# A change to a kernel

A Trainium2 kernel in raw Bass. Each change is traced through the code before it is run; then its result is given, and at the end why.

## The inputs

From the reference program:

~~~python
D_MODEL = 1024
BATCH = 1
SEQ = 128
DEPTH = 2
DEC_BATCH = 1
DEC_SEQ = 256
PAST_LEN = 128
GRID_W = 64
N_EVEN = (DEPTH + 1) // 2
N_ODD = DEPTH // 2
CONV_DIM = 512
CONV_K = 3
POOL_WINDOWS = (2, 4, 8, 16)
N_POOL = 4
POOL_DIM = 512
POOL_GROUP = POOL_DIM // N_POOL
EVEN_IN = 3 * CONV_DIM + POOL_DIM
EVEN_MIX = CONV_DIM + POOL_DIM
N_HEADS = 8
QK_NOPE = 128
QK_ROPE = 64
QK_HEAD = QK_NOPE + QK_ROPE
V_DIM = 128
Q_RANK = 384
KV_RANK = 256
ROPE_THETA = 10000.0
Q_BLOCK = 128
FNET_GROUPS = 4
FNET_GROUP_DIM = 64
FNET_DIM = FNET_GROUPS * FNET_GROUP_DIM
ODD_IN = Q_RANK + KV_RANK + QK_ROPE + FNET_DIM
ODD_MIX = N_HEADS * V_DIM + FNET_DIM
D_FF = 2816
N_EXPERTS = 8
TOP_K = 2
D_FF_EXPERT = 1792
ALPHA = (2 * DEPTH) ** 0.25
BETA = (8 * DEPTH) ** -0.25
LN_EPS = 1e-5
RMS_EPS = 1e-6
kernel_name = "hybrid_diffusion_prefix_trunk_step"
~~~

The reference program's inputs, by name, type and shape:

~~~text
x_prompt: float32 [1, 128, 1024]
x_sample: float32 [1, 256, 1024]
cache_ckv: float32 [1, 1, 128, 256]
cache_kpe: float32 [1, 1, 128, 64]
c: float32 [1, 1024]
c_ctx: float32 [1024]
ada_w: float32 [2, 1024, 6144]
ada_b: float32 [2, 6144]
ln_g: float32 [2, 2, 1024]
ln_b: float32 [2, 2, 1024]
ev_w_in: float32 [1, 1024, 2048]
ev_conv_w: float32 [1, 3, 512]
ev_pool_w: float32 [1, 4, 128, 128]
ev_pool_scale: float32 [1, 512]
ev_w_out: float32 [1, 1024, 1024]
ffn_w_gate: float32 [1, 1024, 2816]
ffn_w_up: float32 [1, 1024, 2816]
ffn_w_down: float32 [1, 2816, 1024]
od_w_in: float32 [1, 1024, 960]
od_q_norm: float32 [1, 384]
od_kv_norm: float32 [1, 256]
od_w_q_b: float32 [1, 384, 1536]
od_w_kv_b: float32 [1, 256, 2048]
od_fnet_w: float32 [1, 256, 256]
od_w_out: float32 [1, 1280, 1024]
moe_router: float32 [1, 1024, 8]
moe_w_gate: float32 [1, 8, 1024, 1792]
moe_w_up: float32 [1, 8, 1024, 1792]
moe_w_down: float32 [1, 8, 1792, 1024]
~~~

## The kernel

This version passes the check below. Parts that the changes do not touch are left out, as marked.

~~~python
from contextlib import ExitStack
import numpy as np
import concourse.bass as bass
from concourse import mybir
F32 = mybir.dt.float32
F32R = mybir.dt.float32r
I32 = mybir.dt.int32
ALU = mybir.AluOpType
ACT = mybir.ActivationFunctionType
AX = mybir.AxisListType
P = 128
D = 1024
KD = D // P
SEQ, DEC, PAST = 128, 256, 128
TOK = SEQ + DEC
NG = TOK // P
DEPTH = 2
# ... lines 18 to 34 left out
SLOT = 6144
PANEL = SLOT // KD
NPANEL = 6 * D // PANEL
UCOL = 256
# ... lines 39 to 45 stand in the diff
    for name, a in parts:
        out[name] = (at, a.shape[1])
        at += a.shape[1]
    return out, np.ascontiguousarray(np.concatenate([a for _, a in parts], 1).astype(np.float32))
def base_constants():
    n = np.arange(P)
    row = lambda v: np.tile(np.asarray(v, np.float32)[None, :], (P, 1))
    cand = [(e, r) for e in range(NE) for r in (1, 2)]
    return columns([
        ("ident", np.eye(P)),
        ("iota", row(n)),
        ("before", (n[:, None] < n[None, :]).astype(np.float32)),
        ("ones", np.ones((P, P))),
        ("expert", row(np.tile(np.arange(NE), NG))),
        ("item", row(np.arange(TABLE))),
        ("cand_code", row([e + NE * r for e, r in cand])),
# ... lines 62 to 67 stand in the diff
    half = ROPE // 2
    inv = 10000.0 ** (-np.arange(0, half, 2) / half)
    ar, ac = (t // GRID_W)[:, None] * inv, (t % GRID_W)[:, None] * inv
    ang = np.concatenate([ar, ar, ac, ac], -1)
    rot = np.zeros((ROPE, ROPE))
# ... lines 73 to 77 left out
    two = lambda m: np.kron(np.eye(2), m)
    dft = lambda n: 2 * np.pi * (np.outer(np.arange(n), np.arange(n)) % n) / n
    pos = lambda n: np.concatenate([np.cos(dft(n)), np.sin(dft(n))], 1) / np.sqrt(n * FGD)
    long = pos(DEC).reshape(DEC // P, P, 2 * DEC).transpose(1, 0, 2).reshape(P, -1)
    return columns([
        ("cos", np.tile(np.cos(ang).T, (2, 1))),
# ... lines 84 to 91 left out
        at = 0
# ... lines 93 to 103 left out
        n, at = self.n, self.n % RING
# ... lines 105 to 110 left out
class Ring:
    def __init__(self):
        self.landed, self.used, self.units = [0] * 4, [0] * 4, {}
    def unit(self, name, slot, dmas):
        before = self.used[slot]
        self.landed[slot] += 16 * dmas
        self.used[slot] += 1
        self.units[name] = (slot, self.landed[slot], before)
class Chain:
    def __init__(self, eng, sem):
        self.eng, self.sem, self.n = eng, sem, 0
    def __call__(self, ins):
        ins.then_inc(self.sem, 1)
        self.n = self.n + 1
# ... lines 125 to 134 stand in the diff
        r.unit(("ada", n), at, 1)
    before_ff = list(r.used)
    for name, at in ((("ada", 12), 1), (("odin", 0), 2), (("odin", 1), 3), (("ada", 13), 0)):
        r.unit(name, at, 1)
    pair = (list(r.landed), list(r.used))
    for i in range(NH // 2):
        r.unit(("pair", i), 3, PAIR_DMAS)
    for name, at in ((("odout", 0), 1), (("odout", 1), 2), (("ada", 15), 3), (("ada", 14), 1)):
        r.unit(name, at, 1)
# ... lines 144 to 147 left out
RING = 6
PIECE = 1024
PAIR_DMAS = 3 + 3 + 2 + 2
def build(nc, x_prompt, x_sample, cache_ckv, cache_kpe, c, c_ctx, ada_w, ada_b, ln_g, ln_b, ev_w_in, ev_conv_w,
# ... lines 152 to 155 left out
    with ctx:
        def sb(name, shape, dt=F32):
            return ctx.enter_context(nc.sbuf_tensor("sb_" + name, shape, dt))
# ... lines 159 to 161 left out
        WR = sb("ring", [P, 4, SLOT])
# ... lines 163 to 166 left out
        X = sb("x", [P, NG, D])
        HT = sb("ht", [P, KD, TOK])
        GB = sb("gate_rows", [P, 2, D])
        LG = sb("ln_gain", [P, D])
        LB = sb("ln_bias", [P, D])
        T = sb("temp", [P, D])
        CST = sb("constants", [P, BASE_ROWS.shape[1]])
        MT = sb("mod_cols", [P, DEPTH, 6 * KD, 2])
        ROWS = sb("rows", [NROWS, P])
# ... lines 176 to 183 stand in the diff
        SM = sb("small", [P, 160])
        TAB = sb("item_table", [1, 1 + 2 * TABLE], I32)
        SCR = sb("scratch", [P, SCRATCH])
        scratch_at = nc.sbuf_base - 4 * SCRATCH
        PS = ctx.enter_context(nc.psum_tensor("ps", [P, 8, 512], F32))
        def cst(name, rows=P):
            at, n = BASE[name]
            return CST[0:rows, at:at + n]
        ident = cst("ident")
        def carve(*parts):
# ... lines 194 to 197 left out
            assert at <= SCRATCH, at
            return out
        ZW, UW = SEQ + DEC + 4, SEQ + DEC + 32
        UX, UB, Z, UP, ICNT, SA, SBB, CV, MIX, PW = carve(
            4 * TOK, 4 * TOK, 4 * ZW, 4 * UW, 4 * TOK, UW, UW, ZW, 8 * TOK, 4 * P)
        r4 = lambda a, n: a.rearrange("p (a n) -> p a n", a=n)
        UX, UB, Z, UP, ICNT, MIX, PW = (r4(a, n) for a, n in
                                            ((UX, 4), (UB, 4), (Z, 4), (UP, 4), (ICNT, 4), (MIX, 8), (PW, 4)))
        PP = MIX[:, 4:8, :]
# ... lines 207 to 217 left out
        FT = r4(AT[:, 1536:1536 + 2 * TOK], 2)
        cut = np.cumsum([0, 2 * TOK, TOK, 256, 1024, 1024, 2 * TOK, 2 * TOK])
# ... lines 220 to 223 left out
        (HK, _, PM, XT, YACC, PG, ESIL, EH, POSA, GA, MS) = carve(
            NG * D, NG * D, TOK, D, NG * D, TOK, UCOL, UCOL, CODES * NG, CODES * NG, 900)
# ... lines 226 to 228 left out
        XES = AS[:, 0:2 * D].rearrange("p (s n) -> p s n", s=2)
        EHS = AS[:, 2 * D:2 * D + 2 * UCOL].rearrange("p (s n) -> p s n", s=2)
        YS = AS[:, 2 * D + 2 * UCOL:4 * D + 2 * UCOL].rearrange("p (s n) -> p s n", s=2)
# ... lines 232 to 238 stand in the diff
            f3_ps gt pj_ps pj_a pj_d qrot_ps qp_ready s_ps nmax e_done p_ready pt_ps pt_ready o_ps o_ready
            lgt_ps lgt_sb lg_ps hkt_ps hk hk_lo dx_ps dx_sb d_ready ex_ready m_ready pos_ps tab_ready pos_ready
            gu_ps esil eh t_ps yd ysb y_lo x_last pg_ready ptt_ps pt_sb cb_ps cb_done mp_ready disp_ps xe_done
# ... lines 242 to 248 stand in the diff
         f1_ps, fa, f2_ps, ft, f3_ps, gt, pj_ps, pj_a, pj_d, qrot_ps, qp_ready, s_ps, nmax, e_done, p_ready, pt_ps,
         pt_ready, o_ps, o_ready, lgt_ps, lgt_sb, lg_ps, hkt_ps, hk, hk_lo, dx_ps, dx_sb, d_ready, ex_ready, m_ready, pos_ps, tab_ready, pos_ready,
         gu_ps, esil, eh, t_ps, yd, ysb, y_lo, x_last, pg_ready, ptt_ps, pt_sb, cb_ps, cb_done, mp_ready, disp_ps,
         xe_done, gates_t, gates_out, x_full, hi_done, lo_done, w_used, hx_hi, hx_lo, fh_hi, fh_lo, xe_hi, eht_hi, eht_lo,
# ... lines 253 to 265 left out
        def stream_piece(base_n, base_landed, per_unit, unit, c):
            at = (base_n + c) % RING
            return unit * RING + (base_n + c), at, unit * per_unit[at] + (base_landed[at] + per_unit[at])
        ff_piece = lambda unit, c: stream_piece(ff_n, ff_landed, FF_UNIT_LANDED, unit, c)
        e_piece = lambda unit, c: stream_piece(e_n, e_landed, E_UNIT_LANDED, unit, c)
# ... lines 271 to 278 stand in the diff
        def keys(qt):
            return (0, 1) if qt == 0 else (1, 4)
        def slot(name):
            return WR[:, ring.units[name][0], :]
        def wait_unit(eng, name):
            sl, land, _ = ring.units[name]
            eng.wait_ge(landed[sl], land)
# ... lines 286 to 291 left out
        def _(sp):
            def free(name):
                sl, _, before = ring.units[name]
                if before:
                    sp.wait_ge(used[sl], before)
            def panel(dst, src, n, k, name):
                sp.dma_start(dst[:, 0:k * n].rearrange("p (k n) -> p k n", k=k),
                             src.rearrange("(k p) n -> p k n", p=P)).then_inc(landed[ring.units[name][0]], 16)
# ... lines 300 to 303 left out
            def raw_free(n, more=0):
                if isinstance(n, int) and n < RING:
                    return
                sp.wait_ge(lo_done, n - (RING - 1) + more)
            def gate_up_piece(piece, gate, up, more=0):
# ... lines 309 to 311 left out
                sp.dma_start(dst[:, :, 0:UCOL], gate).then_inc(raw_in[at], 16)
                sp.dma_start(dst[:, :, UCOL:2 * UCOL], up).then_inc(raw_in[at], 16)
            def down_piece(piece, down, free=False):
# ... lines 315 to 317 left out
                sp.dma_start(RAW[:, at, :], down).then_inc(raw_in[at], 16)
# ... lines 319 to 321 left out
            def ff_gate_up(piece, u, c):
                cols = bass.ds(u * UCOL, UCOL)
# ... lines 324 to 326 left out
            def moe_gate_up(piece, e, u, c, more=0):
                one, rows, cols = bass.ds(e, 1), slice(2 * c * P, (2 * c + 2) * P), slice(u * UCOL, (u + 1) * UCOL)
                gate_up_piece(piece, moe_w_gate[0, one, rows, cols].rearrange("e (k p) n -> p (e k) n", p=P),
                              moe_w_up[0, one, rows, cols].rearrange("e (k p) n -> p (e k) n", p=P), more)
            def moe_down(piece, e, f):
                down_piece(piece, moe_w_down[0, bass.ds(e, 1), f * P:(f + 1) * P, :].rearrange("e p n -> p (e n)"),
                           free=f == 0)
# ... lines 334 to 341 left out
            def ada(n):
                l, p = divmod(n, NPANEL)
                if n:
                    load(("ada", n), ada_w[l, :, p * PANEL:(p + 1) * PANEL])
                else:
                    dst = slot(("ada", 0)).rearrange("p (k n) -> p k n", k=KD)
                    src = ada_w[0].rearrange("(k p) n -> p k n", p=P)
                    half = PANEL // 2
                    sp.dma_start(dst[:, :, 0:half], src[:, :, 0:half]).then_inc(half_in, 16)
# ... lines 351 to 363 stand in the diff
                ada(n)
            sp.wait_ge(used[0], ring_before_ff[0])
            for c in range(4):
                ff_gate_up(FF_FIRST[c], 0, c)
            for n in (10, 11):
                ada(n)
            ff_down(FF_FIRST[4], 0, 0)
            with sp.Fori(0, FF_ITERS) as i:
# ... lines 372 to 377 left out
            sp.wait_ge(y_ps, 2 * NG)
            ada(12)
# ... lines 380 to 384 left out
            with sp.Fori(0, NH // 2) as i:
                sp.wait_ge(used[3], i + pair_base[1][3])
# ... lines 387 to 399 left out
            sp.wait_ge(used[0], ring.used[0])
# ... lines 401 to 410 left out
            for g in range(NG):
                sp.wait_ge(x_full, 3 * NG + g + 1) if g < NG - 1 else sp.wait_ge(x_last, 1)
                out = y_prompt[0] if g == 0 else y_sample[0, (g - 1) * P:g * P, :]
                sp.dma_start(out, X[:, g, :]).then_inc(out_done, 16)
            sp.wait_ge(out_done, 16 * NG)
            sp.wait_ge(kv_out, 32)
        @block.gpsimd
        def _(pool):
            ch = Chain(pool, pool_chain)
            def store_gate(n):
                l, j = divmod(n, 2)
                pool.wait_ge(gates_out, n + 1)
                pool.dma_start(gate_rows[l, 2 * j:2 * j + 2, :].rearrange("a (k p) -> k a p", p=P),
                               GS[:, 2 * j:2 * j + 2, :]).then_inc(stored, 16)
            def ln_params(l, j):
                done = 2 * l + j
# ... lines 427 to 433 stand in the diff
            def gain_bias(done):
                pool.wait_ge(lnp_in, 48 * (done + 1))
                for g in range(NG if done < 2 * DEPTH - 1 else NG - 1):
                    pool.wait_ge(ln_x, NG * done + g + 1)
                    if done < 2 * DEPTH - 1:
                        pool.wait_ge(xt_t, 2 * NG * (done + 1) + 2 * g + 2)
                    ch(pool.tensor_tensor(X[:, g, :], X[:, g, :], LG[:, :], ALU.mult))
                    pool.tensor_tensor(X[:, g, :], X[:, g, :], LB[:, :], ALU.add).then_inc(x_full, 1)
# ... lines 442 to 450 stand in the diff
                pool.wait_ge(u_act, g + 1)
                src, width, step, bufs = UP[:, g, :], UW, 1, (SA, SBB)
                while step < win:
                    width -= step
                    dst = bufs[0]
                    ch(pool.tensor_tensor(dst[:, 0:width], src[:, 0:width], src[:, step:step + width], ALU.add))
                    src, bufs, step = dst, (bufs[1], bufs[0]), step * 2
                for tok, at, n in SEGU:
                    lo = at - win // 2
                    ch(pool.tensor_tensor(PP[:, g, tok:tok + n], src[:, lo:lo + n], ICNT[:, g, tok:tok + n], ALU.mult))
                for tok, at, n in SEGU:
                    last = pool.tensor_tensor(PP[:, g, tok:tok + n], PP[:, g, tok:tok + n], UP[:, g, at:at + n], ALU.subtract)
# ... lines 463 to 468 stand in the diff
            pool.dma_start(OC, odd_rows).then_inc(oddc_in, 16)
            pool.dma_start(DC, dft_rows).then_inc(oddc_in, 16)
            pool.dma_start(KVN, od_kv_norm[0].partition_broadcast(P)).then_inc(kvn_in, 16)
            pool.dma_start(FNW, od_fnet_w[0].rearrange("(k p) n -> p k n", p=P)).then_inc(fnw_in, 16)
            pool.dma_start(CK, cache_ckv[0, 0]).then_inc(cache_in, 16)
            for b in range(2):
                pool.dma_start(KDUP[:, 1, b * ROPE:(b + 1) * ROPE], cache_kpe[0, 0]).then_inc(cache_in, 16)
            store_gate(2)
            gain_bias(1)
            ln_params(1, 0)
            for p in range(2 * NG):
                g, b = divmod(p, 2)
# ... lines 481 to 489 left out
            store_gate(3)
            ln_params(1, 1)
            gain_bias(3)
        @block.scalar
        def _(act):
            act.dma_start(ROWS[19:27, :], c_ctx.rearrange("(t p) -> t p", p=P)).then_inc(rows_in, 16)
            act.dma_start(ROWS[27:35, :], latent_cond).then_inc(rows_in, 16)
            act.dma_start(ROWS[0:12, :], ev_conv_w[0].rearrange("k (t p) -> (k t) p", p=P)).then_inc(rows_in, 16)
            act.dma_start(ROWS[12:16, :], ev_pool_scale[0].rearrange("(t p) -> t p", p=P)).then_inc(rows_in, 16)
            act.dma_start(ROWS[16:19, :], od_q_norm[0].rearrange("(t p) -> t p", p=P)).then_inc(rows_in, 16)
            act.dma_start(ROWS[35:67, :], ln_g.rearrange("l j (t p) -> (l j t) p", p=P)).then_inc(rows_in, 16)
# ... lines 501 to 507 stand in the diff
                nc.scalar.activation(SM[:, at + count:at + 2 * count], SM[:, at:at + count], ACT.Sqrt).then_inc(sd_ready, 1)
            def sqrt_ln(n):
                for g in range(NG):
                    sqrt_of(n + g, 2 * g, 1)
            def modulate(st):
                l, j = divmod(st, 2)
                act.wait_ge(mt_ready, st) if st else act.wait_ge(cols_done, MIXER_PANELS)
                for q in (0, 1, 2, 3, 5):
                    g, half = divmod(q, 2)
                    cond = min(g, 1)
                    act.wait_ge(xt_t, 2 * NG * st + q + 1)
                    for b in range(4):
                        k = half * 4 + b
                        last = nc.scalar.activation(HT[:, k, g * P:(g + 1) * P], PS[:, q, b * P:(b + 1) * P], ACT.Identity,
                                                    scale=MT[:, l, (3 * j + 1) * KD + k, cond:cond + 1],
                                                    bias=MT[:, l, 3 * j * KD + k, cond:cond + 1])
                    last.then_inc(ht_a, 1)
            modulate(0)
            for t in range(12):
                act.wait_ge(u_ps, t + 1)
                if t >= 4:
                    dst = (UX, UB)[t // 4 - 1]
                    nc.scalar.copy(dst[:, t % 4, :], PS[:, t % 4, 0:TOK]).then_inc(u_act, 1)
                else:
                    act.wait_ge(z_pad, 2)
                    for tok, at, n in SEGU:
                        last = nc.scalar.copy(UP[:, t % 4, at:at + n], PS[:, t % 4, tok:tok + n])
# ... lines 535 to 541 stand in the diff
            def high(piece, used_up):
                n, at, land = piece
                act.wait_ge(raw_in[at], land)
                if used_up is not None:
                    act.wait_ge(w_used, used_up)
                nc.scalar.copy(WS[:, at, 0, :], RAW[:, at, :]).then_inc(hi_done, 1)
            def ff_hidden(f, b):
                act.wait_ge(g_ps, f + 1)
                nc.scalar.activation(SIL, PS[:, 6, 0:TOK], ACT.Silu).then_inc(sil, 1)
# ... lines 551 to 598 left out
            with act.Fori(0, NH // 2) as i:
                for q in range(3):
                    act.wait_ge(pj_ps, i * 7 + q + 1)
                    nc.scalar.copy(QN[:, q, :] if q < 2 else QP, PS[:, q, 0:TOK]).then_inc(pj_a, 1)
# ... lines 603 to 619 left out
            nc.scalar.copy(LT, PS[0:NE, 0, 0:TOK]).then_inc(lgt_sb, 1)
# ... lines 621 to 664 left out
            y_out(more + 1)
            sqrt_ln(11)
        @block.vector
# ... lines 668 to 673 stand in the diff
            dve.wait_ge(z_pad, 2)
            dve.wait_ge(rows_t, 1)
            V.tensor_copy(COLS[:, :], PS[:, 0, 0:NROWS]).then_inc(cols_ready, 1)
            ch(V.tensor_copy(BCOLS[:, :], PS[:, 0, NROWS:NROWS + DEPTH * 6 * KD]))
            for l in range(DEPTH):
                for j in range(2):
# ... lines 680 to 721 stand in the diff
                ch(V.reciprocal(r, r))
                ch(V.tensor_tensor(w, v, r, ALU.mult))
                ch(V.tensor_tensor(w, w, r, ALU.mult))
                ch(V.tensor_scalar(w, w, -0.5, 1.5, ALU.mult, ALU.add))
                ch(V.tensor_tensor(r, r, w, ALU.mult))
            def layer_norm(st, n_sd, y_of):
                dve.wait_ge(lnp_in, 48 * (st + 1))
                def residual(g):
                    x = X[:, g, :]
                    y = y_of(g)
                    if st:
                        dve.wait_ge(x_full, NG * (st - 1) + g + 1)
                    ch(V.tensor_tensor(T[:, :], y, GB[:, min(g, 1), :], ALU.mult))
                    ch(V.scalar_tensor_tensor(x, x, ALPHA, T[:, :], ALU.mult, ALU.add))
                    for b in range(2):
                        ch(V.bn_stats(SM[:, 16 + 6 * b:22 + 6 * b], X[:, g, b * 512:(b + 1) * 512]))
                    ch(V.bn_aggr(SM[:, 28 + 2 * g:30 + 2 * g], SM[:, 16:28]))
                    V.tensor_scalar(SM[:, 2 * g:2 * g + 1], SM[:, 29 + 2 * g:30 + 2 * g], LN_EPS, None, ALU.add).then_inc(var_ready, 1)
                def normalise(g):
# ... lines 741 to 745 left out
                    if st == 2 * DEPTH - 1 and g == NG - 1:
                        dve.wait_ge(ln_x, NG * st + g + 1)
                        ch(V.tensor_tensor(x, x, LG[:, :], ALU.mult))
                        V.tensor_tensor(x, x, LB[:, :], ALU.add).then_inc(x_last, 1)
# ... lines 750 to 754 left out
            def y_psum(st):
                def y(g):
                    dve.wait_ge(y_ps, NG * st + g + 1)
                    return PS[:, 2 * g:2 * g + 2, :].rearrange("p a n -> p (a n)")
                return y
            def modulate(st):
                l, j = divmod(st, 2)
                dve.wait_ge(mt_ready, st) if st else dve.wait_ge(cols_done, MIXER_PANELS)
                dve.wait_ge(xt_t, 2 * NG * st + 5)
                for k in range(4):
                    last = V.tensor_scalar(HT[:, k, 2 * P:3 * P], PS[:, 4, k * P:(k + 1) * P],
# ... lines 766 to 772 stand in the diff
                for tok, at, n in SEGZ:
                    last = V.tensor_tensor(Z[:, ct, at:at + n], PS[:, ct, tok:tok + n], UX[:, ct, tok:tok + n], ALU.mult)
                last.then_inc(u_dve, 1)
            dve.wait_ge(u_dve, 4)
            for ct in range(4):
                w = ZW - 2
                tap = lambda k: COLS[:, 4 * k + ct:4 * k + ct + 1]
                if ct:
                    dve.wait_ge(mix_conv, ct)
                ch(V.tensor_scalar(CV[:, 0:w], Z[:, ct, 0:w], tap(0), None, ALU.mult))
                ch(V.scalar_tensor_tensor(CV[:, 0:w], Z[:, ct, 1:1 + w], tap(1), CV[:, 0:w], ALU.mult, ALU.add))
                ch(V.scalar_tensor_tensor(CV[:, 0:w], Z[:, ct, 2:2 + w], tap(2), CV[:, 0:w], ALU.mult, ALU.add))
# ... lines 785 to 790 stand in the diff
                    dve.wait_ge(hx_hi, k + 1)
                    V.tensor_tensor(HX[:, 1, k, :], HT[:, k, :], HX[:, 0, k, :].bitcast(F32), ALU.subtract).then_inc(hx_lo, 1)
            ada(range(8, 12), {8: lambda: modulate(1), 10: split_h})
# ... lines 794 to 798 left out
            def ff_hidden(f, b):
# ... lines 800 to 803 left out
                V.tensor_tensor(HF, SIL, PS[:, 7, 0:TOK], ALU.mult).then_inc(ff_h, 1)
# ... lines 805 to 830 left out
            V.tensor_scalar(SM[:, 70:82], T[:, 101:101 + 72:6], LN_EPS, None, ALU.add).then_inc(var_ready, 1)
# ... lines 832 to 836 left out
            dve.wait_ge(kvn_in, 16)
# ... lines 838 to 849 left out
            def rope(x, ps, signal):
                ch(V.tensor_tensor(T[:, 512:768], x, odc("cos"), ALU.mult))
                ch(V.tensor_tensor(T[:, 768:1024], ps, odc("sin"), ALU.mult))
                V.tensor_tensor(x, T[:, 512:768], T[:, 768:1024], ALU.add).then_inc(signal, 1)
            dve.wait_ge(oddc_in, 32)
# ... lines 855 to 862 left out
            for j in range(2):
                dve.wait_ge(f2_ps, j + 1)
                V.tensor_copy(FT[:, j, :], PS[:, 4 + j, 0:TOK]).then_inc(ft, 1)
            for j in range(2):
                dve.wait_ge(f3_ps, j + 1)
                V.tensor_copy(GT[:, j, :], PS[:, j, 0:TOK]).then_inc(gt if j == 0 else o_ready, 1)
            per = 2 + NC6 * 2
            base = ch.n
            with dve.Fori(0, NH // 2) as i:
# ... lines 872 to 879 left out
                for cc in range(NC6 + 4):
                    if cc < NC6:
# ... lines 882 to 885 left out
                        V.tensor_scalar(nm, mx, -SCALE, None, ALU.mult).then_inc(nmax, 1)
                    if 1 <= cc <= NC6:
# ... lines 888 to 892 left out
                        V.tensor_scalar(PB[:, b % 2, 0:n], PB[:, b % 2, 0:n], SM[:, 110 + b % 2:111 + b % 2], None,
                                        ALU.mult).then_inc(p_ready, 1)
# ... lines 895 to 924 left out
            V.tensor_tensor(M, K1, K2, ALU.add).then_inc(m_ready, 1)
# ... lines 926 to 982 left out
            def turned(i):
                dve.wait_ge(ptt_ps, i)
                V.tensor_copy(PT[:, :], PS[:, 6, 0:TOK]).then_inc(pt_sb, 1)
# ... lines 986 to 999 left out
            def item(i, first, j=0):
                for u in range(UNITS_E):
                    v = i * UNITS_E + u
                    dve.wait_ge(esil, v + 1)
                    V.tensor_tensor(EH, ESIL, PS[:, 0, UCOL:2 * UCOL], ALU.mult).then_inc(eh, 1)
# ... lines 1005 to 1042 left out
        def _(pe):
            mm, tr = nc.tensor.matmul, nc.tensor.transpose
            pe.wait_ge(cst_in, 16)
            pe.wait_ge(rows_in, 128)
            nb = DEPTH * 6 * KD
# ... lines 1048 to 1092 stand in the diff
                for q in range(2 * NG):
                    g, half = divmod(q, 2)
                    if half == 0:
                        pe.wait_ge(ln_x, NG * (st - 1) + g + 1) if st else pe.wait_ge(x_in, 32)
                    for b in range(4):
                        k = half * 4 + b
                        last = tr(PS[:, q, b * P:(b + 1) * P], X[:, g, k * P:(k + 1) * P], ident)
                        if (q, b) == (0, 0) and after:
                            release(last, after)
                    last.then_inc(xt_t, 1)
            def h_ready(st):
# ... lines 1104 to 1110 stand in the diff
                if t % 4 == 0:
                    wait_unit(pe, ("evin", t // 4))
                if t >= 4:
                    pe.wait_ge(u_act, t - 3)
# ... lines 1115 to 1131 stand in the diff
                        w = slot(units[k // per])[:, 0:per * D].rearrange("p (k n) -> p k n", k=per)
                        if g == 0:
                            if k % per == 0:
                                wait_unit(pe, units[k // per])
                            ready(k)
                        for h in range(2):
                            last = mm(PS[:, 2 * g + h, :], lhs(k)[:, g * P:(g + 1) * P], w[:, k % per, h * 512:(h + 1) * 512],
                                      start=(k == 0), stop=(k == n - 1))
                            if (k, g, h) == (0, 0, 0) and after:
                                release(last, after)
                        if k == n - 1:
# ... lines 1143 to 1155 stand in the diff
                (lh, ll), (rh, rl) = left, right
                first = mm(out, lh, rh, start=start, stop=False)
                mm(out, lh, rl, start=False, stop=False)
                return first, mm(out, ll, rh, start=False, stop=stop)
            def halves(buf, *at):
                return buf[(slice(None), 0) + at], buf[(slice(None), 1) + at]
            def gate_up_w(piece, k, cols):
                at = (k % 2) * 2 * UCOL
                return tuple(WS[:, piece[1], part, at + cols.start:at + cols.stop] for part in range(2))
            def down_w(piece, h):
                return tuple(WS[:, piece[1], part, h * 512:(h + 1) * 512] for part in range(2))
            def ff_gate_up(f, b, four):
                if not (isinstance(f, int) and f == 0):
                    pe.wait_ge(ff_h, f)
                for j, sig in enumerate((g_ps, up_ps)):
                    for k in range(KD):
# ... lines 1172 to 1175 left out
                        cols = slice(j * UCOL + b * P, j * UCOL + (b + 1) * P)
# ... lines 1177 to 1194 left out
            pe.wait_ge(gates_out, 3)
# ... lines 1196 to 1198 left out
            with pe.Fori(0, FF_ITERS) as i:
                for b in range(2):
                    f = i * 4 + (2 + 2 * b)
                    unit = [ff_piece(i * 2 + b, c) for c in range(RING)]
# ... lines 1203 to 1220 left out
            def latents_turned():
# ... lines 1222 to 1227 left out
                pe.wait_ge(cache_in, 48)
# ... lines 1229 to 1239 left out
            pe.wait_ge(oddc_in, 32)
            pe.wait_ge(odt_a, 6)
            mm(PS[:, 6, 0:DEC], odc("rot"), KPT[:, 2 * P:4 * P], start=True, stop=True).then_inc(rot_ps, 1)
# ... lines 1243 to 1245 left out
            for j in range(2):
                cols = slice(f0 + j * P, f0 + (j + 1) * P)
                mm(PS[:, 2 * j, 0:256], U[:, 0, cols], dft("prompt"), start=True, stop=True).then_inc(f1_ps, 1)
# ... lines 1249 to 1268 left out
            with pe.Fori(0, NH // 2) as i:
# ... lines 1270 to 1289 left out
                mm(PS[:, 7, 0:DEC], odc("rot"), QP[:, P:3 * P], start=True, stop=True).then_inc(qrot_ps, 1)
# ... lines 1291 to 1334 left out
            for q in range(2 * NG):
                if q == 5:
                    pe.wait_ge(gates_out, 4)
# ... lines 1338 to 1471 left out
~~~

## The check

Each version is built for the chip and then run in the instruction-level simulator with its race detector on. The run must end, and the outputs must be finite and agree with the reference within bounds. A version can fail by a data race, a semaphore race, a deadlock, NaN or inf, wrong values, a read of memory that it has not written, or a refusal by the build. The simulator fills memory that was never written with NaN and refuses most reads of bytes that still belong to an earlier tile.

## Change 1, to the kernel above

~~~diff
--- before.py
+++ after.py
@@ -39,7 +39,7 @@
 UNITS_FF = FF // UCOL
 UNITS_E = FFE // UCOL
 CODES = 3 * NE
-SCRATCH = 13600
+SCRATCH = 13504
 TABLE = 16
 def columns(parts):
     at, out = 0, {}
@@ -62,6 +62,7 @@
         ("cand_expert", row([e for e, _ in cand])),
         ("base", row([j if j < NE else 0 for j in range(TABLE)])),
         ("eps", row([LN_EPS])),
+        ("quarters", (n[:, None] % 32 == np.arange(2)[None, :]).astype(np.float32)),
     ])
 def odd_constants():
     t = np.arange(DEC)
@@ -125,10 +126,11 @@
         self.eng.wait_ge(self.sem, self.n)
 def plan():
     r = Ring()
-    for p in range(NPANEL):
-        r.unit(("ada", p), p % 4, 1)
-    for t in range(4):
-        r.unit(("evin", t), t, 1)
+    for p in range(3):
+        r.unit(("ada", p), p, 1)
+    for name, at in ((("evin", 0), 3), (("ada", 3), 0), (("evin", 1), 1), (("ada", 4), 2), (("evin", 2), 3),
+                     (("ada", 5), 0), (("evin", 3), 1), (("ada", 6), 2), (("ada", 7), 3)):
+        r.unit(name, at, 1)
     r.unit(("evout", 0), 0, 1)
     r.unit(("evout", 1), 1, 1)
     for n, at in ((8, 2), (9, 3), (10, 1), (11, 2)):
@@ -176,8 +178,8 @@
         BROWS = sb("mod_bias_rows", [DEPTH * 6 * KD, P])
         COLS = sb("cols", [P, NROWS])
         BCOLS = sb("mod_bias", [P, DEPTH * 6 * KD])
-        SC = sb("silu_cond", [P, KD, 2])
-        STG = sb("mod_stage", [2, 2, PANEL])
+        SC = sb("silu_cond", [P, KD, 32])
+        STG = sb("mod_stage", [P, 2, PANEL])
         GS = sb("gate_stage", [KD, 4, P])
         LT = T[0:NE, 0:TOK]
         ROUT = sb("router", [P, KD, NE])
@@ -232,7 +234,7 @@
         PT = AS[:, 4 * D + 2 * UCOL:4 * D + 2 * UCOL + TOK]
         landed = [sem(f"landed{s}") for s in range(4)]
         used = [sem(f"used{s}") for s in range(4)]
-        names = """cst_in rows_in x_in half_in stored lnp_in pw_in icnt_in oddc_in cache_in kvn_in
+        names = """sc_pad cst_in rows_in x_in half_in stored lnp_in pw_in icnt_in oddc_in cache_in kvn_in
             fnw_in rout_in out_done kv_out rows_t cols_ready sc_ready mm_a mm_b st_a st_b cols_t cols_done mt_ready
             xt_t ht_a ht_d u_ps u_act u_dve z_pad mix_conv pp_ready pm_ps mix_pool y_ps var_ready sd_ready ln_x
             g_ps up_ps sil ff_h odi_ps odu ssq odn kd_ready odt_ps odt_a rot_ps kpt_ready f1_ps fa f2_ps ft
@@ -242,7 +244,7 @@
             gates_t gates_out x_full hi_done lo_done w_used hx_hi hx_lo fh_hi fh_lo xe_hi eht_hi eht_lo
             dve_chain act_chain pool_chain""".split()
         s = {n: sem(n) for n in names}
-        (cst_in, rows_in, x_in, half_in, stored, lnp_in, pw_in, icnt_in, oddc_in, cache_in, kvn_in,
+        (sc_pad, cst_in, rows_in, x_in, half_in, stored, lnp_in, pw_in, icnt_in, oddc_in, cache_in, kvn_in,
          fnw_in, rout_in, out_done, kv_out, rows_t, cols_ready, sc_ready, mm_a, mm_b, st_a, st_b, cols_t, cols_done, mt_ready,
          xt_t, ht_a, ht_d, u_ps, u_act, u_dve, z_pad, mix_conv, pp_ready, pm_ps, mix_pool, y_ps, var_ready, sd_ready,
          ln_x, g_ps, up_ps, sil, ff_h, odi_ps, odu, ssq, odn, kd_ready, odt_ps, odt_a, rot_ps, kpt_ready,
@@ -271,8 +273,8 @@
         ff_used = lambda unit, c: unit * RING + (min(c, 3) + 1 if c < 5 else RING - 1)
         FF_LAST_USED = RING * (UNITS_FF - 1) + 1
         e_used = lambda unit, c: unit * RING + (e_n - RING + c)
-        GATES_AT = {7: (0, 1), 11: (2,), 15: (3,)}
-        FOLDS_AT = {7: (1,), 11: (2,), 14: (3,)}
+        GATES_AT = {11: (2,), 15: (3,)}
+        FOLDS_AT = {11: (2,), 14: (3,)}
         MIXER_PANELS = -(-2 * D // PANEL)
         COMBOS = [(h, qt) for h in range(2) for qt in range(NG)]
         NC6 = len(COMBOS)
@@ -351,13 +353,15 @@
                     sp.dma_start(dst[:, :, half:PANEL], src[:, :, half:PANEL]).then_inc(landed[0], 16)
             sp.dma_start(CST[:, :], base_rows).then_inc(cst_in, 16)
             sp.wait_ge(rows_in, 128)
-            for n in range(NPANEL):
-                ada(n)
-                if n == 1:
-                    sp.dma_start(X[:, 0, :], x_prompt[0]).then_inc(x_in, 16)
-                    sp.dma_start(X[:, 1:NG, :], x_sample[0].rearrange("(g p) d -> p g d", p=P)).then_inc(x_in, 16)
+            ada(0)
+            ada(1)
+            sp.dma_start(X[:, 0, :], x_prompt[0]).then_inc(x_in, 16)
+            sp.dma_start(X[:, 1:NG, :], x_sample[0].rearrange("(g p) d -> p g d", p=P)).then_inc(x_in, 16)
+            ada(2)
             for t in range(4):
                 load(("evin", t), ev_w_in[0, :, EV_ORDER[t] * 512:(EV_ORDER[t] + 1) * 512])
+                ada(3 + t)
+            ada(7)
             for t in range(2):
                 load(("evout", t), ev_w_out[0, (1 - t) * 512:(2 - t) * 512, :])
             for n in (8, 9):
@@ -427,7 +431,7 @@
                 if done:
                     pool.wait_ge(ln_x, NG * done)
                     pool.wait_ge(x_full, NG * done)
-                pool.wait_ge(stored, 16 * max(done + 1, 2))
+                pool.wait_ge(stored, 16 * (done + 1))
                 pool.dma_start(LG[:, :], ln_g[l, j].partition_broadcast(P)).then_inc(lnp_in, 16)
                 pool.dma_start(LB[:, :], ln_b[l, j].partition_broadcast(P)).then_inc(lnp_in, 16)
                 pool.dma_start(GB[:, :, :], gate_rows[l, 2 * j:2 * j + 2, :].partition_broadcast(P)).then_inc(lnp_in, 16)
@@ -442,9 +446,6 @@
             pool.dma_start(PW, ev_pool_w[0].rearrange("g c d -> c g d")).then_inc(pw_in, 16)
             pool.dma_start(ICNT, pool_inv.partition_broadcast(P)).then_inc(icnt_in, 16)
             pool.dma_start(ROUT[:, :, :], moe_router[0].rearrange("(k p) e -> p k e", p=P)).then_inc(rout_in, 16)
-            store_gate(0)
-            store_gate(1)
-            ln_params(0, 0)
             pool.wait_ge(icnt_in, 16)
             pool.wait_ge(z_pad, 2)
             for g, win in enumerate(WINDOWS):
@@ -463,6 +464,9 @@
                     if tok == 0:
                         ch(last)
                 last.then_inc(pp_ready, 1)
+            store_gate(0)
+            ln_params(0, 0)
+            store_gate(1)
             gain_bias(0)
             ln_params(0, 1)
             pool.wait_ge(g_ps, 1)
@@ -501,7 +505,8 @@
             act.dma_start(ROWS[67:99, :], ln_b.rearrange("l j (t p) -> (l j t) p", p=P)).then_inc(rows_in, 16)
             act.dma_start(BROWS[:, :], ada_b.rearrange("l (t p) -> (l t) p", p=P)).then_inc(rows_in, 16)
             act.wait_ge(cols_ready, 1)
-            nc.scalar.activation(SC[:, :, :].rearrange("p k c -> p c k"),
+            act.wait_ge(sc_pad, 1)
+            nc.scalar.activation(SC[:, :, 0:2].rearrange("p k c -> p c k"),
                                  COLS[:, 19:35].rearrange("p (c k) -> p c k", c=2), ACT.Silu).then_inc(sc_ready, 1)
             def sqrt_of(n, at, count):
                 act.wait_ge(var_ready, n)
@@ -535,7 +540,7 @@
                     last.then_inc(u_act, 1)
             for g in range(NPOOL):
                 act.wait_ge(pm_ps, g + 1)
-                nc.scalar.activation(MIX[:, 4 + g, :], PS[:, 6 + g % 2, 0:TOK], ACT.Identity,
+                nc.scalar.activation(MIX[:, 4 + g, :], PS[:, 4 + g % 2, 0:TOK], ACT.Identity,
                                      scale=COLS[:, 12 + g:13 + g]).then_inc(mix_pool, 1)
             sqrt_ln(1)
             modulate(1)
@@ -668,6 +673,7 @@
         def _(dve):
             ch = Chain(dve, dve_chain)
             V = nc.vector
+            V.memset(SC[:, :, :].rearrange("p k c -> p (k c)"), 0.0).then_inc(sc_pad, 1)
             for ct in range(4):
                 V.memset(Z[:, ct, :], 0.0)
                 V.memset(UP[:, ct, :], 0.0).then_inc(z_pad, 1) if ct >= 2 else V.memset(UP[:, ct, :], 0.0)
@@ -680,42 +686,48 @@
                     at = (6 * l + 3 * j + 1) * KD
                     last = V.tensor_scalar(BCOLS[:, at:at + KD], BCOLS[:, at:at + KD], 1.0, None, ALU.add)
             ch(last)
+            def ada_cols(n):
+                l, p = divmod(n, NPANEL)
+                k = PANEL // P
+                at = l * 6 * KD + p * k
+                dve.wait_ge(cols_t, n + 1)
+                V.tensor_tensor(MT[:, l, p * k:(p + 1) * k, :], PS[:, 7, 384:384 + 2 * k].rearrange("p (k c) -> p k c", c=2),
+                                BCOLS[:, at:at + k].unsqueeze(2).broadcast_to([P, k, 2]), ALU.add).then_inc(cols_done, 1)
+            def ada_stage(n):
+                dve.wait_ge(mm_a, n + 1)
+                if n >= 2:
+                    dve.wait_ge(cols_t, n - 1)
+                V.tensor_copy(STG[:, n % 2, 0:384], PS[:, 6, 0:384]).then_inc(st_a, 1)
+                dve.wait_ge(mm_b, n + 1)
+                V.tensor_copy(STG[:, n % 2, 384:768], PS[:, 7, 0:384]).then_inc(st_b, 1)
+            def ada_gate(n, bank=6):
+                a = slice(2 * (n % 2), 2 * (n % 2) + 2)
+                dve.wait_ge(gates_t, n + 1)
+                if n >= 2:
+                    dve.wait_ge(stored, 16 * (n - 1))
+                V.tensor_copy(GS[:, a, :], PS[0:KD, bank, 256 * (n % 2):256 * (n % 2) + 256].rearrange("k (a p) -> k a p", a=2))\
+                    .then_inc(gates_out, 1)
+            def ada_fold(st, panels):
+                l, j = divmod(st, 2)
+                dve.wait_ge(cols_done, panels)
+                lg, lb = (COLS[:, at + (st - 1) * KD:at + st * KD].unsqueeze(2).broadcast_to([P, KD, 2]) for at in (35, 67))
+                shift, scale = (MT[:, l, (3 * j + i) * KD:(3 * j + i + 1) * KD, :] for i in range(2))
+                tmp = T[:, 0:2 * KD].rearrange("p (k c) -> p k c", c=2)
+                ch(V.tensor_tensor(tmp, scale, lb, ALU.mult))
+                ch(V.tensor_tensor(shift, shift, tmp, ALU.add))
+                V.tensor_tensor(scale, scale, lg, ALU.mult).then_inc(mt_ready, 1)
             def ada(group, between={}):
-                def cols(n):
-                    l, p = divmod(n, NPANEL)
-                    k = PANEL // P
-                    at = l * 6 * KD + p * k
-                    dve.wait_ge(cols_t, n + 1)
-                    V.tensor_tensor(MT[:, l, p * k:(p + 1) * k, :], PS[:, 7, 384:384 + 2 * k].rearrange("p (k c) -> p k c", c=2),
-                                    BCOLS[:, at:at + k].unsqueeze(2).broadcast_to([P, k, 2]), ALU.add).then_inc(cols_done, 1)
                 for n in group:
                     if n > group[0]:
-                        cols(n - 1)
-                    dve.wait_ge(mm_a, n + 1)
-                    if n >= 2:
-                        dve.wait_ge(cols_t, n - 1)
-                    V.tensor_copy(STG[:, n % 2, 0:384], PS[0:2, 6, 0:384]).then_inc(st_a, 1)
-                    dve.wait_ge(mm_b, n + 1)
-                    V.tensor_copy(STG[:, n % 2, 384:768], PS[0:2, 7, 0:384]).then_inc(st_b, 1)
+                        ada_cols(n - 1)
+                    ada_stage(n)
                     if n in between:
                         between[n]()
-                cols(group[-1])
+                ada_cols(group[-1])
                 for n in GATES_AT.get(group[-1], ()):
-                    a = slice(2 * (n % 2), 2 * (n % 2) + 2)
-                    dve.wait_ge(gates_t, GATES_AT[group[-1]][-1] + 1)
-                    if n >= 2:
-                        dve.wait_ge(stored, 16 * (n - 1))
-                    V.tensor_copy(GS[:, a, :], PS[0:KD, 6, 256 * (n % 2):256 * (n % 2) + 256].rearrange("k (a p) -> k a p", a=2))\
-                        .then_inc(gates_out, 1)
+                    ada_gate(n)
                 for st in FOLDS_AT.get(group[-1], ()):
-                    l, j = divmod(st, 2)
-                    dve.wait_ge(cols_done, group[-1] + 1)
-                    lg, lb = (COLS[:, at + (st - 1) * KD:at + st * KD].unsqueeze(2).broadcast_to([P, KD, 2]) for at in (35, 67))
-                    shift, scale = (MT[:, l, (3 * j + i) * KD:(3 * j + i + 1) * KD, :] for i in range(2))
-                    tmp = T[:, 0:2 * KD].rearrange("p (k c) -> p k c", c=2)
-                    ch(V.tensor_tensor(tmp, scale, lb, ALU.mult))
-                    ch(V.tensor_tensor(shift, shift, tmp, ALU.add))
-                    V.tensor_tensor(scale, scale, lg, ALU.mult).then_inc(mt_ready, 1)
+                    ada_fold(st, group[-1] + 1)
             def rsqrt(n, at, count):
                 v, r, w = SM[:, at:at + count], SM[:, at + count:at + 2 * count], SM[:, 112:112 + count]
                 dve.wait_ge(sd_ready, n)
@@ -766,7 +778,14 @@
                                            MT[:, l, (3 * j + 1) * KD + k, 1:2], MT[:, l, 3 * j * KD + k, 1:2],
                                            ALU.mult, ALU.add)
                 last.then_inc(ht_d, 1)
-            ada(range(NPANEL), {3: lambda: modulate(0)})
+            ada(range(3))
+            modulate(0)
+            ada_stage(3)
+            ada_cols(3)
+            ada_stage(4)
+            ada_gate(0, 5)
+            ada_cols(4)
+            ada_stage(5)
             for ct in range(4):
                 dve.wait_ge(u_ps, 12 + ct + 1)
                 dve.wait_ge(u_act, 12)
@@ -785,6 +804,12 @@
                 for tok, at, n in SEGZ:
                     last = V.tensor_tensor(MIX[:, ct, tok:tok + n], CV[:, at - 1:at - 1 + n], UB[:, ct, tok:tok + n], ALU.mult)
                 last.then_inc(mix_conv, 1)
+                if ct < 2:
+                    ada_cols(5 + ct)
+                    ada_stage(6 + ct)
+            ada_cols(7)
+            ada_gate(1)
+            ada_fold(1, 8)
             layer_norm(0, 1, y_psum(0))
             def split_h():
                 for k in range(KD):
@@ -1048,45 +1073,50 @@
             tr(PS[:, 0, NROWS:NROWS + nb], BROWS[:, :], ident[0:nb, 0:nb])
             tr(PS[:, 0, 0:NROWS], ROWS[:, :], ident[0:NROWS, 0:NROWS]).then_inc(rows_t, 1)
             def ada(group, after=None, between={}):
-                def turn(n):
-                    pe.wait_ge(st_a, n + 1)
-                    pe.wait_ge(st_b, n + 1)
-                    for k in range(PANEL // P):
-                        last = tr(PS[:, 7, 384 + 2 * k:386 + 2 * k], STG[:, n % 2, k * P:(k + 1) * P], ident[0:2, 0:2])
-                        if k == 0:
-                            release(last, ("ada", n))
-                    last.then_inc(cols_t, 1)
                 for n in group:
-                    w = slot(("ada", n)).rearrange("p (k n) -> p k n", k=KD)
-                    if n:
-                        wait_unit(pe, ("ada", n))
-                    else:
-                        pe.wait_ge(half_in, 16)
-                    if n:
-                        pe.wait_ge(st_a, n)
-                    for h in range(2):
-                        if h and n > group[0]:
-                            pe.wait_ge(cols_done, n)
-                        if h and n == 0:
-                            wait_unit(pe, ("ada", 0))
-                        for k in range(KD):
-                            if (h, k) == (0, 4) and n > group[0]:
-                                turn(n - 1)
-                            last = mm(PS[0:2, 6 + h, 0:384], SC[:, k, :], w[:, k, h * 384:(h + 1) * 384],
-                                      start=(k == 0), stop=(k == KD - 1))
-                            if (n, h, k) == (group[0], 0, 0) and after:
-                                release(last, after)
-                        last.then_inc((mm_a, mm_b)[h], 1)
+                    ada_mm(n, after if n == group[0] else None, n - 1 if n > group[0] else None)
                     if n in between:
                         between[n]()
-                turn(group[-1])
-                pe.wait_ge(cols_done, group[-1] + 1)
+                ada_turn(group[-1], True)
                 for n in GATES_AT.get(group[-1], ()):
-                    l, j = divmod(n, 2)
-                    for cond in range(2):
-                        at = (2 * j + cond) * P
-                        last = tr(PS[0:KD, 6, at:at + P], MT[:, l, (3 * j + 2) * KD:(3 * j + 3) * KD, cond], ident)
-                    last.then_inc(gates_t, 1)
+                    pe.wait_ge(cols_done, group[-1] + 1)
+                    ada_gate(n)
+            def ada_turn(n, free):
+                pe.wait_ge(st_a, n + 1)
+                pe.wait_ge(st_b, n + 1)
+                for k in range(PANEL // P):
+                    last = mm(PS[:, 7, 384 + 2 * k:386 + 2 * k], STG[:, n % 2, k * P:(k + 1) * P], cst("quarters"),
+                              start=True, stop=True)
+                    if k == 0 and free:
+                        release(last, ("ada", n))
+                last.then_inc(cols_t, 1)
+            def ada_mm(n, after=None, turn=None):
+                w = slot(("ada", n)).rearrange("p (k n) -> p k n", k=KD)
+                if n:
+                    wait_unit(pe, ("ada", n))
+                    pe.wait_ge(st_a, n)
+                else:
+                    pe.wait_ge(half_in, 16)
+                for h in range(2):
+                    if h and n:
+                        pe.wait_ge(cols_done, n)
+                    if h and n == 0:
+                        wait_unit(pe, ("ada", 0))
+                    for k in range(KD):
+                        if (h, k) == (0, 4) and turn is not None:
+                            ada_turn(turn, True)
+                        q = 32 * (k % 4)
+                        last = mm(PS[q:q + 32, 6 + h, 0:384], SC[:, k, :], w[:, k, h * 384:(h + 1) * 384],
+                                  start=(k < 4), stop=(k >= 4))
+                        if (h, k) == (0, 0) and after:
+                            release(last, after)
+                    last.then_inc((mm_a, mm_b)[h], 1)
+            def ada_gate(n, bank=6):
+                l, j = divmod(n, 2)
+                for cond in range(2):
+                    at = (2 * j + cond) * P
+                    last = tr(PS[0:KD, bank, at:at + P], MT[:, l, (3 * j + 2) * KD:(3 * j + 3) * KD, cond], ident)
+                last.then_inc(gates_t, 1)
             def release(ins, name):
                 ins.then_inc(used[ring.units[name][0]], 1)
             def x_turned(st, after=None):
@@ -1104,7 +1134,7 @@
                 pe.wait_ge(ht_a, 5 * (st + 1))
                 pe.wait_ge(ht_d, st + 1)
             pe.wait_ge(sc_ready, 1)
-            ada(range(NPANEL), between={3: lambda: x_turned(0)})
+            ada(range(3), between={1: lambda: x_turned(0)})
             h_ready(0)
             for t in range(16):
                 w = slot(("evin", t // 4))[:, 0:4096].rearrange("p (k n) -> p k n", k=KD)
@@ -1115,17 +1145,32 @@
                 for k in range(KD):
                     last = mm(PS[:, t % 4, 0:TOK], w[:, k, (t % 4) * P:(t % 4 + 1) * P], HT[:, k, :],
                               start=(k == 0), stop=(k == KD - 1))
-                    if t % 4 == 0 and t and k == 0:
-                        release(last, ("evin", t // 4 - 1))
+                    if t in (4, 8, 12) and k == 0:
+                        release(last, ("ada", 2 + t // 4))
                 last.then_inc(u_ps, 1)
+                if t == 3:
+                    ada_mm(3, ("evin", 0))
+                if t == 7:
+                    ada_turn(3, False)
+                    ada_mm(4, ("evin", 1))
                 if t == 11:
+                    pe.wait_ge(cols_done, 4)
+                    ada_gate(0, 5)
+                    ada_turn(4, False)
+                    ada_mm(5, ("evin", 2))
                     pe.wait_ge(pw_in, 16)
                     for g in range(NPOOL):
                         pe.wait_ge(pp_ready, g + 1)
+                        if g == 1:
+                            pe.wait_ge(gates_out, 1)
                         if g >= 2:
                             pe.wait_ge(mix_pool, g - 1)
-                        mm(PS[:, 6 + g % 2, 0:TOK], PW[:, g, :], PP[:, g, :], start=True, stop=True).then_inc(pm_ps, 1)
-            def project_out(units, per, lhs, ready, after=None):
+                        mm(PS[:, 4 + g % 2, 0:TOK], PW[:, g, :], PP[:, g, :], start=True, stop=True).then_inc(pm_ps, 1)
+                if t == 15:
+                    ada_turn(5, False)
+                    ada_mm(6, ("evin", 3))
+                    ada_mm(7, None, 6)
+            def project_out(units, per, lhs, ready, after=None, then={}):
                 n = len(units) * per
                 for g in range(NG):
                     for k in range(n):
@@ -1143,13 +1188,19 @@
                             last.then_inc(y_ps, 1)
                         elif g == NG - 1 and k % per == per - 1:
                             release(last, units[k // per])
+                    if g in then:
+                        then[g]()
             def mix_ready(k):
                 if k == 0:
                     pe.wait_ge(u_dve, 4)
                     pe.wait_ge(mix_pool, 4)
                 if k >= 4:
                     pe.wait_ge(mix_conv, k - 3)
-            project_out([("evout", 0), ("evout", 1)], 4, lambda k: MIX[:, (k + 4) % 8, :], mix_ready, ("evin", 3))
+            def last_panel():
+                ada_turn(7, True)
+                pe.wait_ge(cols_done, 8)
+                ada_gate(1)
+            project_out([("evout", 0), ("evout", 1)], 4, lambda k: MIX[:, (k + 4) % 8, :], mix_ready, None, {0: last_panel})
             ada(range(8, 12), ("evout", 1), {8: lambda: x_turned(1)})
             h_ready(1)
             def product(out, left, right, start, stop):
~~~

### Trace

1. The hunks, in order.
- `SCRATCH` 13600 → 13504, and a new constant `quarters` [128, 2], appended last.
- `plan()`: ada and evin panels interleave over the four ring slots.
- `SC` grows to [P, KD, 32] and `STG` to [P, 2, PANEL]. Semaphore `sc_pad` is added. `GATES_AT` and `FOLDS_AT` lose key 7.
- SP: load order ada0, ada1, X, ada2, then evin t and ada 3+t, then ada7.
- Pool: `store_gate(0)`, `ln_params(0, 0)`, `store_gate(1)` move behind the pooling sums. The `stored` wait loses its `max`.
- ACT: waits `sc_pad`. The pool-scale read moves from banks 6/7 to banks 4/5.
- DVE: memset of `SC`. The ada helpers are split out and placed around the convolution.
- PE: column-tiled ada matmuls into banks 6/7, turns through `quarters`, gate 0 in bank 5, gate 1 in bank 6, and `last_panel` inside `project_out`.

2. Space and carving. `SC` goes from 64 to 1024 bytes per partition, the constants grow by 8, and the scratch falls by 384: a net +584. `STG` already reserved its bytes on all partitions. The first carve sums to 3072+1552+1664+1536+832+388+3072+512 = 12628, and the MoE carve to 12308, both under 13504. Other carves and the total are left out, so that closes only for these two.

3. Column tiling. `mm(PS[q:q+32, 6 + h, 0:384], SC[:, k, :], ...)` has M=32, with q = 0, 32, 64, 96 for k = 0..3 and again for k = 4..7. Does a `start` at k=1 clear the sum of k=0? The Trainium skill's PSUM page gives the zero region as bank × written quadrants, so the four starts are independent, and k = 4..7 add. Output starts at 0/32/64/96 are legal column tiles, and all share the full row tile.
The turn computes `STG.T @ quarters`, adding rows n with n%32 == c, so the four partial sums per condition meet. Rows 2..31 of each quadrant are zero because `SC` columns 2..31 are zero. All 128 rows of bank 6 are written before `PS[:, 6, 0:384]` is copied, and all 128 rows of bank 7 before `PS[:, 7, 0:384]` is copied. Values close.

4. `SC` initialisation. The DVE memset increments `sc_pad`; ACT waits 1 and writes columns 0:2, then increments `sc_ready`; PE waits `sc_ready`. Ordered.

5. Ring. Slot 0: ada0, ada3, ada5, evout0. Slot 1: ada1, evin1, evin3, evout1. Slot 2: ada2, ada4, ada6, ada8. Slot 3: evin0, evin2, ada7, ada9. SP issues in the plan's order.
Releases: ada0–2 by turns with `True`; evin0 at `ada_mm(3, ("evin", 0))`; ada3 at t=4 (`2 + t // 4` = 3); evin1 in `ada_mm(4)`; ada4 at t=8; evin2 in `ada_mm(5)`; ada5 at t=12; evin3 in `ada_mm(6)`; ada6 in `ada_turn(6, True)`; ada7 in `last_panel`. Each slot's releases follow its loads, once each. No slot is refilled early and none starves.

6. Is `x_turned(0)`, now after panel 1, too early for bank 0, which DVE still copies into `BCOLS`? `ada_mm(1)` waits `cols_done` 1, which DVE increments after that copy and its `ch` chain. Closed.

7. Deadlock walk. `ada_mm(3)` at t=3 needs `st_a` 3 and `cols_done` 3, both from DVE's `ada(range(3))`. At t=7, `ada_turn(3)` needs `st_a` 4, and `ada_mm(4)` needs `cols_done` 4, which `ada_cols(3)` gives. At t=11 PE does gate 0 then turn 4; DVE does `ada_stage(4)`, `ada_gate(0, 5)`, `ada_cols(4)`, which matches.
At t=15, `ada_mm(6)` needs `cols_done` 6, from `ada_cols(5)` after ct=0. `ada_mm(7)` needs `st_a` 7 and `cols_done` 7, which arrive after ct=0 and ct=1. `project_out` g=0 needs `mix_conv` 4, and DVE finishes ct=3 before waiting in `ada_cols(7)` for `last_panel`. No cycle.

8. Pool. `ln_params(0, 0)` waits `stored` 16 with only one store issued; `ln_params(0, 1)` waits 32 before `store_gate(2)`. `layer_norm(0)` needs `lnp_in` 48, available after gate 0. `store_gate(1)` needs `gates_out` 2, which DVE gives before its layer norm. Closed.

9. Gate contents. Gate 0 reads MT columns 16..23, from panels 2 and 3; PE waits `cols_done` 4. Gate 1 reads 40..47, from panels 6 and 7; PE waits 8. `ada_fold(1, 8)` touches 24..39 only. Correct.

10. Bank 5. Gate 0 is transposed into it after `h_ready(0)`, so the modulation read is over. DVE copies it and increments `gates_out`. The pooling matmul g=1 writes bank 5 after `pe.wait_ge(gates_out, 1)`. That read is protected by this line.

11. Bank 6 for gate 1. PE's `ada_gate(1)` writes `PS[0:8, 6, 256:512]` and increments `gates_t` to 2. DVE's `ada_gate(1)` waits that, then reads the same range and increments `gates_out` to 2. What is PE's next write to bank 6? After `last_panel`, `project_out` does g=1 and g=2 in banks 2..5, with waits only under `if g == 0`. Then `ada(range(8, 12), ("evout", 1), ...)` enters `ada_mm(8, ("evout", 1), None)`, whose k=0 matmul writes `PS[0:32, 6, 0:384]`. This overlaps columns 256:384 on partitions 0..7.

12. What orders that write after DVE's read? The waits ahead of it are `wait_unit(pe, ("ada", 8))` and `pe.wait_ge(st_a, 8)`. `st_a` 8 comes from `ada_stage(7)`, before DVE's `ada_gate(1)`. The ada8 load follows `used[2]` 3, an increment of PE's own. `cols_done` 8 in `last_panel` precedes the gate copy too, and the h=1 wait of `ada_mm(8)` asks for the same 8. `x_turned(1)`, which waits `ln_x`, runs after `ada_mm(8)`. The first printed PE wait on `gates_out` above 1 is `pe.wait_ge(gates_out, 3)`, later still.

13. Did the removed code supply the order? Formerly Pool waited `gates_out` in `store_gate(0)` and `store_gate(1)` before its pooling sums, and PE waited `pp_ready` before reusing banks 6/7. The moves in Pool removed that path; gate 0 got a replacement wait, gate 1 none. The 32 matmuls of g=1 and g=2 make a collision in time unlikely, but they are not an ordering. The skill's PSUM page asks for a semaphore guard per bank × quadrant.

14. The remaining bank-6/7 accesses hold: `ada_mm(n)` h=0 follows `st_a` n, h=1 follows `cols_done` n, and the `STG` buffers wait `cols_t` n-1.

15. Weighing: values, ring and waits close. One unordered pair stands, DVE's read of gate 1 in bank 6 against PE's first matmul of panel 8. It has no happens-before on any schedule, so the race detector is expected to report it, although the data would probably come out right.

Verdict before the run: it fails with a data race (chance of passing: 10 in 100).

### Result

The version failed with a data race.

~~~text
PsumBankConflict: PSUM bank conflict (core 0): PE WRITE(ps) and the earlier DVE READ(ps) both use PSUM bank 6, partitions 0-31, and nothing orders them: the earlier instruction is DVE instruction #73 and engine PE is only synchronized with DVE instructions through #72.
Prior Instruction I-2199 : DVE TensorCopy wait:S[gates_t]>=2 out=[dt.float32@sb_gate_stage_set+256:[[512, 8], [1, 256]]] in=[dt.float32@ps_set+3328:[[4096, 8], [1, 256]]]  update:S[gates_out]++1
Current Instruction I-4236 :  PE Matmult wait:S[st_a]>=8 out=[dt.float32@ps_set+3072:[[4096, 32], [1, 384]]] in=[dt.float32@sb_ring_set+12288:[[24576, 128], [1, 384]], dt.float32@sb_silu_cond_set:[[256, 128], [1, 32]]] start_tensor_calc=True stop_tensor_calc=False tile_size=(128, 32) tile_position=(0, 0)  update:S[used1]++1
~~~

## Trying a fix

Steps 11 to 13 found this fault. DVE I-2199, waiting `gates_t` 2, reads bank 6 for gate 1; PE I-4236, waiting `st_a` 8, is panel 8's first matmul. PE is synchronized only through DVE #72; the gate copy is #73, so PE needs `gates_out` 2.

~~~diff
--- before.py
+++ after.py
@@ -1202,4 +1202,5 @@
                 ada_gate(1)
             project_out([("evout", 0), ("evout", 1)], 4, lambda k: MIX[:, (k + 4) % 8, :], mix_ready, None, {0: last_panel})
+            pe.wait_ge(gates_out, 2)
             ada(range(8, 12), ("evout", 1), {8: lambda: x_turned(1)})
             h_ready(1)
~~~

The second increment of `gates_out` completes with DVE's copy of gate 1, so the new wait orders that bank-6 read before panel 8. It cannot close a cycle: DVE needs only `gates_t` 2, which `last_panel` already gave. Gates 2 and 3 have printed waits for 3 and 4. The remaining risk is a later fault in left-out lines, since `ada` now waits for `cols_done` at its end only for groups with gates. Chance of passing: 85 in 100.

The patched version passed the check.

The run confirms that a wait for `gates_out` 2 closes the reported pair and that the check finds no further fault; the patched version was not run on a chip. It cures the fault and keeps the whole change. It gives up only the freedom of panel 8's first matmuls to start before the gate copy ends. The same wait could stand after `ada_gate(1)` in `last_panel`, earlier than needed.

## Why change 1 failed

The deciding rule is the checker's, and the Trainium skill's PSUM page gives it too: two engines on one bank and quadrant need an order between them. Before the change Pool waited `gates_out` for both stores ahead of its pooling sums, and PE waited `pp_ready` before it rewrote the bank. On a chip nothing orders the pair either. The 32 matmuls between make an overlap unlikely, but no run on a chip shows it (not run).

The trace in hindsight. Steps 11 to 13 decided it, and they hold: they name the copy, the first matmul of panel 8 and the missing wait.

One figure of step 2 is false: with `UCOL` 256 and eight experts the MoE carve sums to 12564, not 12308, which is 256 short. It is still under 13504, so the step's conclusion stands. Recounted and correct: +584 bytes, the first carve of 12628, panels 6 and 7 for gate 1, 32 intervening matmuls, `used[2]` 3.

Step 2 left the total and the other carves open, because those lines are left out. The patched version, which differs by one wait, settles that the space fits and that the ring, the column tiling and the turns through `quarters` satisfy the check. The trace named no second fault, and the run showed none.

To carry over. When a change moves a store or pooling step whose waits also ordered PSUM reuse, find for each evacuation copy the next access by another engine to that bank and quadrant, and require that it be ordered after the copy: by a wait on the copy's own increment, or on one that is itself ordered after the copy. An increment from before the copy does not do.
